# A change to a kernel

A Trainium2 kernel in raw Bass. Each change is traced through the code before it is run; then its result is given, and at the end why.

## The inputs

From the reference program:

~~~python
D_MODEL = 1024
BATCH = 1
SEQ = 512
DEPTH = 2
DEC_BATCH = 1
DEC_SEQ = 64
PAST_LEN = 1024
CHUNK = 64
N_MIXERS = 2
N_A = (DEPTH + 1) // 2
N_B = DEPTH // 2
SGU_CHUNK = 128
D_SGU = 2 * D_MODEL
SGU_GROUP_DIM = 128
SGU_GROUPS = D_SGU // SGU_GROUP_DIM
N_HEADS = 16
Q_LORA = 384
KV_LORA = 256
NOPE_DIM = 64
ROPE_DIM = 32
V_DIM = 64
QK_DIM = NOPE_DIM + ROPE_DIM
ATTN_SCALE = 1.0 / math.sqrt(QK_DIM)
ROPE_BASE = 10000.0
Q_BLOCK = 128
D_FF = 4 * D_MODEL
EPS = 1e-6
NEG_INF = -1e30
kernel_name = 'streaming_sgu_mla_hybrid_step'
_drawn_inputs = setup_inputs
def setup_inputs(seed: int = 0) -> dict:
    key = jax.random.key(seed)
    ks = jax.random.split(key, 24)
    def nrm(k, shape, scale):
        return jax.random.normal(k, shape, jnp.float32) * scale
    def gain(k, shape):
        return 1.0 + 0.1 * jax.random.normal(k, shape, jnp.float32)
    return {
        'x_prompt': nrm(ks[0], (BATCH, SEQ, D_MODEL), 1.0),
        'x_sample': nrm(ks[1], (DEC_BATCH, DEC_SEQ, D_MODEL), 1.0),
        'cache_kv_latent': nrm(ks[2], (N_B, DEC_BATCH, PAST_LEN, KV_LORA), 1.0),
        'cache_k_rope': nrm(ks[3], (N_B, DEC_BATCH, PAST_LEN, ROPE_DIM), 1.0),
        'mix_norm_g': gain(ks[4], (DEPTH, D_MODEL)),
        'mlp_norm_g': gain(ks[5], (DEPTH, D_MODEL)),
        'sgu_w_in': nrm(ks[6], (N_A, D_MODEL, 2 * D_SGU), D_MODEL ** -0.5),
        'sgu_norm_g': gain(ks[7], (N_A, D_SGU)),
        'sgu_w_s': nrm(ks[8], (N_A, SGU_GROUPS, SGU_CHUNK, SGU_CHUNK), 0.5 * SGU_CHUNK ** -0.5),
        'sgu_b_s': gain(ks[9], (N_A, SGU_GROUPS, SGU_CHUNK)),
        'sgu_w_out': nrm(ks[10], (N_A, D_SGU, D_MODEL), D_SGU ** -0.5),
        'mla_w_in': nrm(ks[11], (N_B, D_MODEL, Q_LORA + KV_LORA + ROPE_DIM), D_MODEL ** -0.5),
        'mla_q_norm_g': gain(ks[12], (N_B, Q_LORA)),
        'mla_kv_norm_g': gain(ks[13], (N_B, KV_LORA)),
        'mla_w_uq': nrm(ks[14], (N_B, Q_LORA, N_HEADS * QK_DIM), Q_LORA ** -0.5),
        'mla_w_ukv': nrm(ks[15], (N_B, KV_LORA, N_HEADS * (NOPE_DIM + V_DIM)), KV_LORA ** -0.5),
        'mla_q_nope_g': gain(ks[16], (N_B, NOPE_DIM)),
        'mla_q_rope_g': gain(ks[17], (N_B, ROPE_DIM)),
        'mla_k_nope_g': gain(ks[18], (N_B, NOPE_DIM)),
        'mla_k_rope_g': gain(ks[19], (N_B, ROPE_DIM)),
        'mla_w_o': nrm(ks[20], (N_B, N_HEADS * V_DIM, D_MODEL), (N_HEADS * V_DIM) ** -0.5),
        'mlp_w_up': nrm(ks[21], (DEPTH, D_MODEL, D_FF), D_MODEL ** -0.5),
        'mlp_w_down': nrm(ks[22], (DEPTH, D_FF, D_MODEL), D_FF ** -0.5),
    }
def setup_inputs(seed=0):
    import zlib
    import numpy as np
    out = dict(_drawn_inputs(seed))
    spreads = {}
    factors = {'cache_k_rope': 3.539,
     'mla_q_norm_g': 8.0,
     'mla_q_nope_g': 8.0,
     'mla_q_rope_g': 8.0,
     'mla_k_nope_g': 8.0}
    for name, (base, spread) in spreads.items():
        noise = np.random.default_rng([zlib.crc32(name.encode()), seed]).standard_normal(out[name].shape)
        drawn = base * np.exp(spread * noise) if base else spread * noise
        out[name] = jnp.asarray(drawn.astype(out[name].dtype))
    for name, factor in factors.items():
        out[name] = (out[name] * factor).astype(out[name].dtype)
    return out
~~~

## The kernel

This version passes the check below. Parts that the changes do not touch are left out, as marked.

~~~python
from contextlib import ExitStack
import numpy as np
import concourse.bass as bass
from concourse import mybir
F32 = mybir.dt.float32
F32R = mybir.dt.float32r
ALU = mybir.AluOpType
ACT = mybir.ActivationFunctionType
AX_X = mybir.AxisListType.X
P = 128
D = 1024
KD = D // P
SEQ, DEC, PAST = 512, 64, 1024
T = SEQ + DEC
TH = T // 2
NT = 5
# ... lines 17 to 21 left out
HEADS, NOPE, ROPE, VD = 16, 64, 32, 64
QK = NOPE + ROPE
QL, KL = 384, 256
KEYS = SEQ + PAST + DEC
# ... lines 26 to 30 left out
HG = 4
# ... lines 32 to 44 left out
PAIRS = 4
# ... lines 46 to 66 left out
PIECES, PV = [], []
# ... lines 68 to 75 left out
NP, NV = len(PIECES), len(PV)
# ... lines 77 to 141 left out
def build_trunk(nc, xt, gains, stream, ws, bs, sgu_gcol, sgu_grow, cache_ct, cache_krt, lat_g, q_nope_g,
                q_rope_g, k_nope_g, rope_cs, mask_rows, out_x, out_kv, out_kr, out_v):
    with ExitStack() as ctx:
# ... lines 145 to 160 left out
        kT = place("kT", [P, HG, KEYS], F32, a_at)
# ... lines 162 to 200 left out
        sq_sum = scratch("sq_sum", [P, T])
        act_t = scratch("act_t", [P, 2, T])
# ... lines 203 to 246 left out
        ps = ctx.enter_context(nc.psum_tensor("ps", [P, 8, 512], F32))
# ... lines 248 to 258 left out
        unit_done = sem_of("unit_done")
# ... lines 260 to 271 left out
        x_sq = sem_of("x_sq")
        first_sq = sem_of("first_sq")
        first_sq_added = sem_of("first_sq_added")
        sq_added = sem_of("sq_added")
# ... lines 276 to 307 left out
        lat_turned = sem_of("lat_turned")
        lat_hi = sem_of("lat_hi")
        lat_split = sem_of("lat_split")
        kr_turned = sem_of("kr_turned")
        kr_set = sem_of("kr_set")
# ... lines 313 to 388 left out
        def sample_at(pair, kt):
            if pair == 0:
                return kt * P
            return DEC + kt * P if kt < 8 else 0
# ... lines 393 to 399 stand in the diff
            if n == 0:
                return [(side[:, 0:DEC], SEQ, T)]
            if n == 1:
                return [(bank, 0, SEQ)]
            if n == 2:
                return [(side[:, 0:DEC], SEQ, T), (side[:, P:2 * P], 0, P)]
            return [(bank[:, P:SEQ], P, SEQ)]
        def latent_target(L):
            t = L % NT
# ... lines 409 to 411 left out
        def take_piece(eng, copy, p, g, piece_set):
            item, tiles = PIECES[p]
            w = len(tiles) * P
            eng.wait_ge(piece_turned, g * NP + (p + 1))
            if p >= DEEP:
                eng.wait_ge(pv_done, g * NV + (pv_of(p - DEEP) + 1))
            copy(turned[:, p % DEEP, 0:w], ps[:, PIECE_BANK + p % RING, 0:w]).then_inc(piece_set, 1)
# ... lines 419 to 424 left out
        def _(sp):
# ... lines 426 to 429 left out
            def plain(first, end, lows):
                for unit in range(first, end):
                    sp.wait_ge(split_lo, unit - first + lows + 1)
                    sp.dma_start(raw[:, unit % SLOTS, :], stream[unit]).then_inc(raw_loaded[unit % SLOTS], 16)
            def quarter(q, unit0, low0, dve_low0, last):
                for j in range(4, 12):
                    sp.wait_ge(split_lo, q * Q_LOW + (low0 - 4 + j - 3))
                    sp.dma_start(raw[:, j % SLOTS, :], stream[q * 16 + (unit0 + j)]).then_inc(raw_loaded[j % SLOTS], 16)
                for j in range(12, 16 if last else 20):
                    i = (j - 12) // 2
                    sp.wait_ge(split_lo, q * Q_LOW + (low0 + 4 + (i + 1) * len(POOL_LOW)))
                    sp.wait_ge(low_set, q * Q_DVE_LOW + (dve_low0 + (i + 1) * len(DVE_LOW)))
                    sp.dma_start(raw[:, j % SLOTS, :], stream[q * 16 + (unit0 + j)]).then_inc(raw_loaded[j % SLOTS], 16)
# ... lines 443 to 449 left out
        def _(pool):
# ... lines 451 to 462 left out
            def split(u, n, i, first=False, done_shift=0, high_shift=0):
                if not first:
# ... lines 465 to 467 left out
                    pool.wait_ge(unit_done, units)
                pool.wait_ge(raw_loaded[u], 16 if first else loads)
                nc.gpsimd.tensor_scalar(w_hi[:, u, :], raw[:, u, :], 1.0, 0.0, ALU.mult, ALU.add).then_inc(split_hi, 1)
# ... lines 471 to 475 left out
            nc.gpsimd.tensor_scalar(w_hi[:, 0, left], raw[:, 0, left], 1.0, 0.0, ALU.mult, ALU.add).then_inc(first_half, 1)
# ... lines 477 to 479 left out
            nc.gpsimd.tensor_scalar(w_hi[:, 0, right], raw[:, 0, right], 1.0, 0.0, ALU.mult, ALU.add).then_inc(split_hi, 1)
# ... lines 481 to 483 left out
            for u in range(1, SLOTS):
                split(u, u, 0, first=True)
            LATER = dict(done_shift=D_IN - U_IN, high_shift=-(U_IN - U_MLP0))
            with pool.Fori(1, U_MLP0 // SLOTS + 1, 1) as i:
                for u in range(SLOTS):
                    split(u, i * SLOTS + u, i)
            def low_unit(j, cast):
                u = j % SLOTS
# ... lines 492 to 510 stand in the diff
            def rope_products(tiles, rows):
                n = tiles.stop - tiles.start
                part = q_tok[0:rows, tiles, :, NOPE:QK]
                a, b = rope_a[0:rows, tiles], rope_b[0:rows, tiles]
                def table(which, lo, hi):
                    return cs_q[0:rows, which, tiles, lo:hi].unsqueeze(2).broadcast_to([rows, n, HG, hi - lo])
                h = ROPE // 2
                nc.gpsimd.tensor_tensor(a, part, table(0, 0, ROPE), ALU.mult).then_inc(q_step, 1)
                nc.gpsimd.tensor_tensor(b[:, :, :, 0:h], part[:, :, :, h:ROPE], table(1, 0, h),
# ... lines 520 to 522 left out
            with pool.Fori(0, NG, 1) as g:
# ... lines 524 to 531 left out
                for steps, tiles, rows in ((8, slice(0, 4), P), (11, slice(4, 5), DEC)):
                    rope_products(tiles, rows)
                    pool.wait_ge(q_step, g * 11 + steps)
                    nc.gpsimd.tensor_tensor(q_tok[0:rows, tiles, :, NOPE:QK], rope_a[0:rows, tiles],
                                            rope_b[0:rows, tiles], ALU.add).then_inc(q_ready, 1)
# ... lines 537 to 553 left out
        def _(pe):
# ... lines 555 to 559 left out
            def feature_tile(u, f, n, operand, ready, count, middle=None):
# ... lines 561 to 574 left out
                last.then_inc(unit_done, 1)
            H = (h_hi, h_lo)
            HID = (hid_hi, hid_lo)
            def norm_sums(s):
                if s == 0:
                    pe.wait_ge(first_sq_added, 2 * KD)
                else:
                    pe.wait_ge(sq_added, 9 * s + 1)
# ... lines 583 to 598 left out
            def token_chunk(chunk, parity, first_unit, width, between=None, h_count=None, tiles=None,
                            halves_apart=False, pack=False):
                for j in range(1 if h_count == 0 else 0, 4):
# ... lines 602 to 604 left out
                    for t in range(NT):
                        if j == 0:
# ... lines 607 to 610 left out
                            if tiles is not None and t in (0, 3):
                                pe.wait_ge(tile_read, tiles + (1 if t == 0 else 2))
# ... lines 613 to 643 left out
            last.then_inc(unit_done, 1)
            token_chunk(0, 0, 0, 512, h_count=0,
                        between={2: lambda: norm_sums(0)})
# ... lines 647 to 679 left out
            def product(i, p, op, bank, opens, ready):
                for k in range(PAIRS):
# ... lines 682 to 684 left out
                    out, first, last = ps[:, bank, 0:TH], opens and k == 0, k == PAIRS - 1
# ... lines 686 to 690 left out
                done.then_inc(unit_done, 1)
            def mlp(f0, l0, dve_l0, b0, h_count, s, spread_n):
# ... lines 693 to 729 left out
                with pe.Fori(1, 4, 1) as q:
# ... lines 731 to 735 left out
            def turn_latents(pieces):
                for L in pieces:
                    t = L % NT
# ... lines 739 to 754 stand in the diff
                for p in pieces:
                    pe.reg_mov(filled, g * pieces_by(p) + (p // 2 + 1))
                    pe.wait_ge(ident_set, 1)
                    pe.wait_ge(piece_set(p), filled)
                if waited:
                    pe.reg_mov(freed, g * NO + waited)
                    pe.wait_ge(ident_set, 1)
                    pe.wait_ge(out_read, freed)
                elif n == 0:
                    pe.reg_mov(freed, g * KT_N + KT_N)
                    pe.wait_ge(ident_set, 1)
                    pe.wait_ge(vals_set, freed)
                for m, kt in enumerate(PIECES[pieces[0]][1]):
                    for hh in range(2):
                        h = 2 * a + hh
                        to = slice(hh * VD, hh * VD + VD)
                        if kind == "prompt":
                            bank = SAMPLE_OUT if (a, blk) == (1, 0) else PROMPT_OUT
                            at = P if (a, blk) == (1, 0) else blk * P
                            last = nc.tensor.matmul(ps[to, bank, at:at + P], vals[:, kt, h * VD:(h + 1) * VD],
                                                    turned[:, pieces[hh] % DEEP, m * P:(m + 1) * P],
                                                    start=(kt == 0), stop=(kt == blk), skip_group_check=True)
                        else:
                            w = min(P, SKEYS - kt * P)
                            last = nc.tensor.matmul(ps[to, SAMPLE_OUT, 0:DEC], vals[0:w, 4 + kt, h * VD:(h + 1) * VD],
                                                    turned[0:w, pieces[0] % DEEP, m * P + hh * DEC:m * P + hh * DEC + DEC],
                                                    start=(kt == 0), stop=(kt == 8), skip_group_check=True)
                last.then_inc(pv_done, 1)
# ... lines 783 to 791 stand in the diff
                            pe.wait_ge(piece_odd, g * (NP - EVEN_PIECES))
                        last = three(ps[0:ROWS[t], q_bank(t), 0:HG * QK], cqT_hi[:, k, cols(t)], cqT_lo[:, k, cols(t)],
# ... lines 794 to 804 stand in the diff
                pe.wait_ge(split_lo, g * 4 + (L_GRP + 4))
                def turn_keys(j):
                    r = key_rows(j)
# ... lines 808 to 817 left out
                for j in range(KT_N):
# ... lines 819 to 822 left out
                    elif j == 3:
                        pe.wait_ge(q_read, g * NT + NT)
                    elif not first:
# ... lines 826 to 828 left out
                        last = three(ps[0:r, key_bank(j), :], cT_hi[:, k, keys], cT_lo[:, k, keys],
                                     w_hi[:, 3, w], w_lo[:, 3, w], k == 0, k == 1)
# ... lines 831 to 837 stand in the diff
                            out = ps[0:QK, 0, t * P:(t + 1) * P] if t < 4 else ps[0:QK, 1, 0:DEC]
                            last = nc.tensor.transpose(out, krr[0:rk, t, :], ident[0:rk, 0:rk])
                            if t >= 3:
# ... lines 841 to 847 stand in the diff
                            pe.reg_mov(freed, g * NT + (t - 1))
                        pe.wait_ge(ident_set, 1)
# ... lines 850 to 852 left out
                        for h in range(HG):
                            last = nc.tensor.transpose(ps[0:QK, t % 2, h * P:h * P + rq], q_tok[0:rq, t, h, :],
# ... lines 855 to 897 left out
                def turn(p):
                    item, tiles = PIECES[p]
# ... lines 900 to 943 left out
            def o_parts(ks, last=False):
# ... lines 945 to 949 left out
                if last:
                    done.then_inc(unit_done, 1)
# ... lines 952 to 964 left out
        def _(dve):
            def norm_stats(s):
                dve.wait_ge(stat_summed, s + 1)
                nc.vector.tensor_scalar(var_tok[:, 0:4], ps[:, STAT, 0:4], 1.0 / D, EPS, ALU.mult,
                                        ALU.add).then_inc(var_set, 1)
                nc.vector.tensor_scalar(var_tok[0:DEC, 4:5], ps[0:DEC, STAT, 4:5], 1.0 / D, EPS, ALU.mult,
                                        ALU.add).then_inc(var_set, 1)
# ... lines 972 to 980 left out
            def fold_samples(n, out, bank):
                width = out.shape[1]
                dve.wait_ge(fold_set, n + 1)
                nc.vector.tensor_tensor(out, ps[0:DEC, bank, 0:width], mixed[0:DEC, 0:width], ALU.add).then_inc(folded, 1)
            def clear_sums():
                nc.vector.memset(sq_sum[:], 0.0).then_inc(sq_added, 1)
            def low_part(m, s, nth=None):
                nth = m if nth is None else nth
                dve.wait_ge(h_hi_set, nth + (8 * s + 1))
                xm, hm, lm = x[:, ds(m, 1), :], h_hi[:, ds(m, 1), :], h_lo[:, ds(m, 1), :]
                nc.vector.scalar_tensor_tensor(out=lm, in0=xm, scalar=gains_sb[:, s, ds(m, 1)],
                                               in1=hm.bitcast(F32), op0=ALU.mult,
                                               op1=ALU.subtract).then_inc(h_ready, 1)
            def add_square(m, slot, s, nth=None):
                nth = m if nth is None else nth
                dve.wait_ge(x_sq, nth + (8 * s - 7))
                dve.wait_ge(sq_added, nth + (9 * s - 7))
# ... lines 998 to 1003 stand in the diff
            def next_operand(m, slot, s, nth=None):
                low_part(m, s, nth)
                add_square(m, slot, s, nth)
            def add_to_x(u, m, f, n):
                dve.wait_ge(unit_done, n + 1)
                dve.wait_ge(tile_read, f + 2)
                xm = x[:, ds(m, 1), :].rearrange("p o (n c) -> p (o n) c", n=2)
                nc.vector.tensor_tensor(xm, tile_psum(u % 2), xm, ALU.add).then_inc(tile_read, 1)
# ... lines 1012 to 1016 left out
            for n in range(2 * KD):
# ... lines 1018 to 1021 left out
                else:
                    dve.wait_ge(sq_added, 1)
                nc.vector.tensor_tensor(half, ps[:, 5 + n % 3, 0:TH], half, ALU.add).then_inc(first_sq_added, 1)
# ... lines 1025 to 1034 left out
            nc.vector.tensor_scalar(ss_v1[:], ss_v1[:], 1.0 / DS, EPS, ALU.mult, ALU.add).then_inc(rms_v_step, 1)
# ... lines 1036 to 1045 left out
            def gate(half):
                dve.wait_ge(half_loaded, half * 48 + 48)
                with dve.Fori(0, 2, 1) as i:
                    for u in range(4):
# ... lines 1050 to 1055 left out
                        dve.wait_ge(unit_done, f + (U_SGU + 1))
# ... lines 1057 to 1065 left out
                        nc.vector.scalar_tensor_tensor(
                            out=mixed[:, 0:SEQ].rearrange("p (c i) -> p c i", c=4),
                            in0=ps[:, b, :].rearrange("p (c i) -> p c i", c=4), scalar=sgu_g[:, ds(g, 1)],
                            in1=bias.broadcast_to([P, 4, P]), op0=ALU.mult, op1=ALU.add).then_inc(mix_read, 1)
                        nc.vector.scalar_tensor_tensor(
                            out=mixed[:, SEQ:T].unsqueeze(1), in0=ps[:, b + 1:b + 2, 0:DEC],
                            scalar=sgu_g[:, ds(g, 1)], in1=bias[:, :, 0:DEC], op0=ALU.mult,
                            op1=ALU.add).then_inc(mix_read, 1)
                        dve.wait_ge(u_set, g + 1)
                        dve.wait_ge(mix_read, g * 2 + 6)
                        nc.vector.tensor_tensor(mixed[:], mixed[:], act_t[:, slot, :], ALU.mult).then_inc(y_set, 1)
# ... lines 1077 to 1095 left out
            def mlp(f0, d0, unit0, l0, dve_l0, cast0, sum0, t0, b0, sq0, s, spread_n, last_s):
# ... lines 1097 to 1099 left out
                def add_weights(q, i, n):
# ... lines 1101 to 1105 left out
                    if n == 0:
                        dve.wait_ge(lifted, q * PAIRS + (sum0 // 4 + i + 1))
                        nc.vector.tensor_tensor(s1, s1, a22, ALU.add).then_inc(w_sum_set, 1)
# ... lines 1109 to 1122 left out
                def low_block(q, i, b):
                    dve.wait_ge(w_cast, q * Q_CAST + (cast0 + 4 + PRODUCTS * i + b + 1))
# ... lines 1125 to 1130 left out
                def up(q):
                    for j in range(8):
                        i, second = j // 2, j % 2
                        dve.wait_ge(unit_done, q * QUARTER + (d0 + j + 1))
# ... lines 1135 to 1166 left out
                def down(q, next_s=None):
                    for i in range(PAIRS):
# ... lines 1169 to 1171 left out
                        def add(p, m, cols, bank):
                            dve.wait_ge(unit_done, p0 + (p + 1))
                            dve.wait_ge(tile_read, e0 + p)
                            nc.vector.tensor_tensor(x[:, m, cols], ps[:, bank, 0:TH], x[:, m, cols],
                                                    ALU.add).then_inc(tile_read, 1)
# ... lines 1177 to 1179 left out
                        def end_sums(n):
                            if i + 1 < PAIRS:
                                add_weights(q, i + 1, n)
                        first, second = slice(0, TH), slice(TH, T)
                        if next_s is not None and i == 0:
                            clear_sums()
                        add(0, i + 4, second, Z)
                        if i == 0:
                            low_operand(q, PAIRS - 1, 2, slice(4, 7), slice(5, 8))
                        end_sums(2)
# ... lines 1190 to 1208 stand in the diff
                        dve.wait_ge(unit_done, p0 + 7)
                        dve.wait_ge(tile_read, e0 + 6)
                        nc.vector.tensor_tensor(halves(x[:, i + 4, :]),
                                                ps[:, X, 0:TH].unsqueeze(1).broadcast_to([P, 2, TH]),
                                                halves(x[:, i + 4, :]), ALU.add).then_inc(tile_read, 1)
                    if next_s is not None:
                        low_part(7, next_s, 7)
                        add_last_squares(next_s)
                with dve.Fori(0, 3, 1) as q:
# ... lines 1218 to 1224 left out
            nc.vector.memset(krr[:, :, 0:NOPE], 0.0).then_inc(krr_step, 1)
            nc.vector.scalar_tensor_tensor(out=gq_col[0:NOPE, :], in0=gq_col[0:NOPE, :], scalar=SCALE,
                                           in1=gk_col[0:NOPE, :], op0=ALU.mult, op1=ALU.mult).then_inc(gq_step, 1)
            nc.vector.memset(gq_col[NOPE:QK, :], SCALE).then_inc(gq_step, 1)
# ... lines 1229 to 1240 left out
            def norm_latents(which, steps, roots, sums_wanted):
                parts = [(0, QL), (QL, KL), (QL + KL, ROPE)]
                dve.wait_ge(ss_lat_set, sums_wanted)
                for w in which:
                    nc.vector.tensor_scalar(ss_lat[:, w, :], ss_lat[:, w, :], 1.0 / parts[w][1], EPS, ALU.mult,
                                            ALU.add).then_inc(lat_step, 1)
# ... lines 1247 to 1257 left out
                                                       op1=ALU.mult).then_inc(lat_ready, 1)
            def split_latents(pieces):
                for L in pieces:
# ... lines 1261 to 1269 stand in the diff
                dve.wait_ge(lat_ready, 3 * NT)
                for tiles, r in ((slice(0, 4), P), (slice(4, 5), DEC)):
                    k_in = lat[0:r, tiles, QL + KL:QL + KL + ROPE]
                    a, b = rope_a[0:r, tiles, 0, :], rope_b[0:r, tiles, 0, :]
                    nc.vector.tensor_tensor(a, k_in, cs_sb[0:r, 0, tiles, :], ALU.mult).then_inc(krr_step, 1)
                    nc.vector.tensor_tensor(b[:, :, 0:half], k_in[:, :, half:ROPE], cs_sb[0:r, 1, tiles, 0:half],
                                            ALU.mult).then_inc(krr_step, 1)
                    nc.vector.tensor_tensor(b[:, :, half:ROPE], k_in[:, :, 0:half], cs_sb[0:r, 1, tiles, half:ROPE],
                                            ALU.mult).then_inc(krr_step, 1)
                dve.wait_ge(krr_step, 7)
# ... lines 1280 to 1285 stand in the diff
            def low_out(n, g):
                kt = g * 2 + n // 2
                dve.wait_ge(out_hi, g * NO + (n + 1))
                for src, lo, hi in out_part(n):
                    last = nc.vector.tensor_tensor(hid_lo[:, ds(kt, 1), lo:hi], src.unsqueeze(1),
# ... lines 1291 to 1293 left out
            def head_group(g, first):
# ... lines 1295 to 1305 left out
                def query_step(n):
                    if n == 0:
                        dve.wait_ge(q_step_d, g * 9 + 5)
                        nc.vector.tensor_tensor(ss_q2[:], ss_q[:, :, :, 0], ss_q[:, :, :, 1],
                                                ALU.add).then_inc(q_step_d, 1)
                    elif n == 1:
                        dve.wait_ge(q_step_d, g * 9 + 6)
                        nc.vector.tensor_scalar(ss_q[:, :, :, 0:2], ss_q2[:].unsqueeze(3).broadcast_to([P, NT, HG, 2]),
                                                1.0 / NOPE, EPS, ALU.mult, ALU.add).then_inc(q_step_d, 1)
                        nc.vector.tensor_scalar(ss_q[:, :, :, 2], ss_q[:, :, :, 2], 1.0 / ROPE, EPS, ALU.mult,
                                                ALU.add).then_inc(q_step_d, 1)
# ... lines 1317 to 1322 left out
                def norm_keys(j):
# ... lines 1324 to 1327 left out
                    nc.vector.tensor_tensor(
                        k_norm[0:r, j % 3], ps[0:r, key_bank(j), 0:HG * NOPE].rearrange("p (h c) -> p h c", h=HG),
                        inv_k[0:r, j % 2].unsqueeze(2).broadcast_to([r, HG, NOPE]), ALU.mult).then_inc(k_ready, 1)
                def take_queries(t):
                    r = ROWS[t]
                    dve.wait_ge(q_turned, g * NT + (t + 1))
                    nc.vector.tensor_scalar(
                        qT[0:QK, :, cols(t)], ps[0:QK, t % 2, :].rearrange("p (h c) -> p h c", h=HG)[:, :, 0:r],
                        gq_col[0:QK, 0:1], None, ALU.mult).then_inc(qT_set, 1)
                for j in range(KT_N):
# ... lines 1338 to 1341 left out
                    nc.vector.reduce_sum(ss_k[0:r, j % 2], k_sq[0:r, j % 2].rearrange("p (h c) -> p h c", h=HG),
                                         AX_X).then_inc(k_summed, 1)
                    if j >= 1:
                        invert_key_roots(j - 1)
                        norm_keys(j - 1)
# ... lines 1347 to 1352 stand in the diff
                invert_key_roots(KT_N - 1)
                norm_keys(KT_N - 1)
# ... lines 1355 to 1393 left out
        def _(act):
# ... lines 1395 to 1401 left out
            def copy_low_half(bank, width):
                nc.scalar.copy(mixed[0:DEC, 0:width], ps[DEC:2 * DEC, bank, 0:width]).then_inc(fold_set, 1)
# ... lines 1404 to 1411 left out
            def square(m, slot, late=None):
                to = act_t[:, slot, :] if late is None else late_sq[:, late, :]
                nc.scalar.activation(to.unsqueeze(1), x[:, ds(m, 1), :], ACT.Square).then_inc(x_sq, 1)
# ... lines 1415 to 1420 left out
            def norm_take(n):
                act.wait_ge(rms_spread, n + 1)
                a, b = spread_banks(n)
                nc.scalar.copy(rms_bc[:, 0:SEQ], ps[:, a, :]).then_inc(rms_bc_set, 1)
                nc.scalar.copy(rms_bc[:, SEQ:T], ps[:, b, 0:DEC]).then_inc(rms_bc_set, 1)
# ... lines 1426 to 1442 left out
            nc.scalar.copy(h_pair[:, :, 0:DEC], h_hi[:, :, SEQ:T]).then_inc(pair_set, 1)
            act.wait_ge(h_ready, KD)
            nc.scalar.copy(h_pair[:, :, DEC:2 * DEC], h_lo[:, :, SEQ:T]).then_inc(pair_set, 1)
# ... lines 1446 to 1449 left out
            for c in range(4):
# ... lines 1451 to 1453 left out
                for t in (range(NT) if c == 3 else (3, 4, 0, 1, 2)):
# ... lines 1455 to 1457 left out
                    else:
                        act.wait_ge(unit_done, c * 4 + 4)
# ... lines 1460 to 1471 left out
            def gate(half):
                with act.Fori(0, 2, 1) as i:
                    for u in range(4):
# ... lines 1475 to 1477 left out
                        nc.scalar.activation(act_t[:, u % 2, :], act_t[:, u % 2, :], ACT.Gelu).then_inc(u_set, 1)
                        act.wait_ge(y_set, g + 1)
                        nc.scalar.copy(hid_hi[:, ds(m, 1), :], mixed[:].unsqueeze(1)).then_inc(hid_hi_set, 1)
# ... lines 1481 to 1493 left out
            def mlp(f0, d0, unit0, dve_l0, cast0, sum0, t0, b0, sq0, s, spread_n, last_s):
                norm_root(s)
                norm_take(spread_n)
                def cast_unit(q, j):
                    u = j % SLOTS
                    act.wait_ge(raw_loaded[u], q * 64 + loads_of(unit0 + j))
                    nc.scalar.copy(w_hi[:, u, :], raw[:, u, :]).then_inc(w_cast, 1)
                def cast_block(q, i, b):
# ... lines 1502 to 1506 left out
                    nc.scalar.copy(block_of(w_hi, b), factor(i, b)).then_inc(w_cast, 1)
                def lift(q, i):
# ... lines 1509 to 1512 left out
                    nc.scalar.copy(ps[:, S1_BANK, :], raw[:, slot, 0:512]).then_inc(lifted, 1)
                def cast_operand(i, ops, tmp):
                    nc.scalar.copy(op_hi[:, ops, i, :], hb[:, tmp, :]).then_inc(hid_hi_set, 1)
# ... lines 1516 to 1537 left out
                def down(q, next_s, to_come):
                    for i in range(PAIRS):
                        p0 = q * QUARTER + (d0 + 8 + PRODUCTS * i)
                        e0 = q * QUARTER + (f0 + 8 + PRODUCTS * i + 3)
                        for b in range(PRODUCTS):
                            if i + 1 < PAIRS:
                                act.wait_ge(unit_done, p0 + (b + 1))
                                cast_block(q, i + 1, b)
                                if b == 4 and i + 2 < PAIRS:
                                    lift(q, i + 2)
                            elif b in (1, 3, 5, 6) and to_come:
                                act.wait_ge(unit_done, p0 + (b + 1))
# ... lines 1550 to 1555 stand in the diff
                            act.wait_ge(stored, 16)
                            operand_and_square(i + 4, 1, next_s, i if i + 1 < PAIRS else None)
                        elif not to_come:
# ... lines 1559 to 1561 left out
                with act.Fori(0, 3, 1) as q:
# ... lines 1563 to 1570 left out
            for k in range(2):
                nc.scalar.copy(cT_hi[:, k, SEQ:SEQ + PAST], cache_raw[:, k, :]).then_inc(cache_hi, 1)
            norm_root(2)
            act.wait_ge(rms_set, 3)
            act.wait_ge(set_up, SETUPS)
            def take_latents(pieces):
                for L in pieces:
# ... lines 1578 to 1586 stand in the diff
                at, width = (0, QL) if c == 0 else (QL, KL + ROPE)
                for t in range(NT):
                    r = ROWS[t]
                    if t < NT - 1:
                        act.wait_ge(tok_done, 16 + 4 * c + t + 1)
                    else:
                        act.wait_ge(unit_done, D_IN + 4 * c + 4)
# ... lines 1594 to 1605 left out
            nc.scalar.activation(rms_lat[:, 1:3, :], ss_lat[:, 1:3, :], ACT.Sqrt).then_inc(rms_lat_set, 1)
            act.wait_ge(unit_done, D_GRP)
            act.dma_start(kT[NOPE:QK, :, SEQ:SEQ + PAST],
# ... lines 1609 to 1621 stand in the diff
                              lat[:, 0:4, QL:QL + KL]).then_inc(stored, 16)
                act.dma_start(out_kv[SEQ:T, :], lat[0:DEC, 4, QL:QL + KL]).then_inc(stored, 16)
                act.dma_start(out_kr[0:SEQ, :].rearrange("(t p) c -> p t c", p=P),
                              krr[:, 0:4, NOPE:QK]).then_inc(stored, 16)
                act.dma_start(out_kr[SEQ:T, :], krr[0:DEC, 4, NOPE:QK]).then_inc(stored, 16)
            def high_out(n, g):
                kt = g * 2 + n // 2
                act.wait_ge(stored, 16 * 5)
                act.wait_ge(pv_done, g * NV + ([PV.index(v) for v in PV if OUT_AFTER.get(v[:3], NO - 1) == n][-1] + 1))
# ... lines 1631 to 1633 left out
            def head_group(g, first):
# ... lines 1635 to 1638 left out
                for t in range(NT):
# ... lines 1640 to 1642 left out
                    else:
                        act.wait_ge(unit_done, g * 4 + (D_GRP + 3))
                    if t >= 2:
                        act.wait_ge(q_step_d, g * 9 + (t - 1))
                    nc.scalar.activation(q_sq[0:r, t % 2, :], ps[0:r, q_bank(t), 0:HG * QK], ACT.Square).then_inc(q_sq_set, 1)
                    nc.scalar.copy(q_tok[0:r, t].rearrange("p h c -> p (h c)"),
                                   ps[0:r, q_bank(t), 0:HG * QK]).then_inc(q_read, 1)
                def key_root(j):
                    act.wait_ge(k_summed, g * KT_N + (j + 1))
                    nc.scalar.activation(rms_k[:, j % 2], ss_k[:, j % 2], ACT.Sqrt, bias=eps_col[:, 0:1],
                                         scale=1.0 / NOPE).then_inc(rms_k_set, 1)
# ... lines 1654 to 1661 left out
                for j in range(KT_N):
# ... lines 1663 to 1666 left out
                    else:
                        act.wait_ge(unit_done, g * 4 + (D_GRP + 4))
                    if j >= 2:
                        act.wait_ge(k_summed, g * KT_N + (j - 1))
                    nc.scalar.activation(k_sq[0:r, j % 2, :], ps[0:r, b, 0:HG * NOPE], ACT.Square).then_inc(k_sq_set, 1)
                    if j >= 1:
                        key_root(j - 1)
                    nc.scalar.copy(vals[0:r, j, :], ps[0:r, b, HG * NOPE:512]).then_inc(vals_set, 1)
                    if j == 1:
                        act.wait_ge(q_step_d, g * 9 + 9)
                        nc.scalar.activation(rms_q[:], ss_q[:], ACT.Sqrt).then_inc(rms_q_set, 1)
# ... lines 1678 to 1684 stand in the diff
                    at = stat_of(i)
                    nc.scalar.activation(dst, src, ACT.Exp, bias=neg_max[:, at:at + 1],
                                         accum_out=sums[:, at:at + 1]).then_inc(probs_set, 1)
# ... lines 1688 to 1817 left out
~~~

## The check

Each version is built for the chip and then run in the instruction-level simulator with its race detector on. The run must end, and the outputs must be finite and agree with the reference within bounds. A version can fail by a data race, a semaphore race, a deadlock, NaN or inf, wrong values, a read of memory that it has not written, or a refusal by the build. The simulator fills memory that was never written with NaN and refuses most reads of bytes that still belong to an earlier tile. The race detector takes semaphore waits and drains, with what follows from them, as order. Queue order serves between TensorE's matmuls and transposes, except in the row-tile case below; on another engine it does not order a compute instruction's write after an earlier compute instruction's read, whatever the distance. It also counts as data races, when nothing orders them, two engines on one PSUM bank and 32-partition quadrant, reads included; two matmuls from different row tiles of one tiling mode into one bank and quadrant; and two Pool instructions in which different Q7 cores both read or both write the same 16 partitions, the cores being counted from each operand's start partition. A wait on an engine's compute instruction covers its earlier compute instructions. Most reads of SBUF or PSUM bytes last written under another tensor's name are refused, padding included.

## Change 1, to the kernel above

~~~diff
--- before.py
+++ after.py
@@ -393,7 +393,11 @@
         def q_bank(t):
             return (2, 3, 4, 0, 1)[t]
         def latent_bank(L):
-            return 2 + L % 3 if L < NT else 5 + (L - NT) % 3
+            return 2 + L % 3 if L < NT else 5 + (L - NT) // 2
+        def latent_col(L):
+            return 0 if L < NT else (L - NT) % 2 * 2 * P
+        def bank_mates(L):
+            return L + 1 if L < NT else min(2 * NT, L + 2 - (L - NT) % 2)
         def out_part(n):
             bank = ps[:, PROMPT_OUT, :]
             side = ps[:, SAMPLE_OUT, :]
@@ -492,19 +496,28 @@
                 pool.wait_ge(w_cast, cast)
                 nc.gpsimd.tensor_tensor(w_lo[:, u, :], raw[:, u, :], w_hi[:, u, :].bitcast(F32),
                                         ALU.subtract).then_inc(split_lo, 1)
-            def quarter(q, cast0, last):
+            def add_square(i, s):
+                pool.wait_ge(x_sq, 2 * i + (8 * s - 7))
+                pool.wait_ge(sq_added, i + (9 * s - 7))
+                nc.gpsimd.tensor_tensor(sq_sum[:], sq_sum[:], act_t[:, 0, :], ALU.add).then_inc(sq_added, 1)
+            def quarter(q, cast0, last, next_s=None):
                 for j in range(4):
                     low_unit(j, q * Q_CAST + (cast0 + j + 1))
                 for i in range(PAIRS):
+                    if next_s is not None and i >= 2:
+                        add_square(i - 2, next_s)
                     for b in POOL_LOW:
                         pool.wait_ge(w_cast, q * Q_CAST + (cast0 + 4 + PRODUCTS * i + b + 1))
                         nc.gpsimd.tensor_tensor(block_of(w_lo, b), factor(i, b), block_of(w_hi, b).bitcast(F32),
                                                 ALU.subtract).then_inc(split_lo, 1)
+                if next_s is not None:
+                    add_square(PAIRS - 2, next_s)
                 if not last:
                     for j in range(4):
                         low_unit(j, q * Q_CAST + (cast0 + 4 + PRODUCTS * PAIRS + j + 1))
-            with pool.Fori(0, 4, 1) as q:
+            with pool.Fori(0, 3, 1) as q:
                 quarter(q, 0, False)
+            quarter(3, 0, False, 2)
             with pool.Fori(U_IN // SLOTS + 1, U_GRP // SLOTS + 1, 1) as i:
                 for u in range(SLOTS):
                     split(u, i * SLOTS + u, i, **LATER)
@@ -739,16 +752,17 @@
                     r = ROWS[t]
                     n_k, at = (3, 0) if L < NT else (2, QL)
                     pe.wait_ge(lat_ready, L + 1)
-                    if L in (3, 4, 8, 9):
+                    if L in (3, 4):
                         pe.wait_ge(lat_split, L - 2)
+                    col = latent_col(L)
                     for k in range(n_k):
-                        last = nc.tensor.transpose(ps[:, latent_bank(L), k * P:k * P + r],
+                        last = nc.tensor.transpose(ps[:, latent_bank(L), col + k * P:col + k * P + r],
                                                    lat[0:r, t, at + k * P:at + (k + 1) * P], ident[0:r, 0:r])
                     last.then_inc(lat_turned, 1)
             token_chunk(4, 0, L_IN, QL, between={2: lambda: norm_sums(2)}, h_count=2 * KD, tiles=F_O, halves_apart=True)
             pe.wait_ge(var_set, 6)
             token_chunk(5, 1, L_IN + 4, KL + ROPE, halves_apart=True,
-                        between={1: lambda: turn_latents(range(0, 3)), 2: lambda: turn_latents(range(3, NT))})
+                        between={1: lambda: turn_latents(range(0, 2)), 2: lambda: turn_latents(range(2, NT))})
             def times_values(n, g):
                 kind, a, blk, pieces = PV[n]
                 waited = {("prompt", 1, 0): 1, ("prompt", 1, 1): 2}.get((kind, a, blk))
@@ -783,9 +797,11 @@
             def head_group(g, first):
                 if first:
                     pe.wait_ge(lat_split, NT)
-                for k in range(3):
+                everything = range(NT)
+                for k, tiles in ([(0, range(3)), (1, range(3)), (0, range(3, NT)), (1, range(3, NT)), (2, everything)] if first
+                                 else [(k, everything) for k in range(3)]):
                     pe.wait_ge(split_lo, g * 4 + (L_GRP + k + 1))
-                    for t in range(NT):
+                    for t in tiles:
                         if first and k == 0 and t == 3:
                             pe.wait_ge(tok_read, 10 + 30)
                         elif k == 0 and t == 1 and not first:
@@ -794,11 +810,12 @@
                                      w_hi[:, k, 0:HG * QK], w_lo[:, k, 0:HG * QK], k == 0, k == 2)
                         if k == 2 and t < NT - 1:
                             last.then_inc(q_done, 1)
-                    last.then_inc(unit_done, 1)
-                    if k == 1 and first:
-                        turn_latents(range(NT, 2 * NT))
-                    elif k == 0 and not first:
-                        times_values(NV - 1, g - 1)
+                    if NT - 1 in tiles:
+                        last.then_inc(unit_done, 1)
+                        if k == 1 and first:
+                            turn_latents(range(NT, 2 * NT))
+                        elif k == 0 and not first:
+                            times_values(NV - 1, g - 1)
                 if first:
                     pe.wait_ge(lat_split, 2 * NT)
                     pe.wait_ge(cache_split, 2)
@@ -831,7 +848,7 @@
                     last.then_inc(kv_done if j < KT_N - 1 else unit_done, 1)
                     if j >= 3:
                         turn_keys(j - 3)
-                    if first and j == 4:
+                    if first and j == 3:
                         pe.wait_ge(krr_step, 9)
                         for t in range(NT):
                             rk = ROWS[t]
@@ -841,7 +858,7 @@
                                 last.then_inc(kr_turned, 1)
                     for t in turns_behind(j):
                         if first and t == 0:
-                            pe.wait_ge(kr_set, 2)
+                            pe.wait_ge(kr_set, HG + 1)
                         rq = ROWS[t]
                         pe.reg_mov(filled, g * 2 + (1 if t < 4 else 2))
                         if t >= 2:
@@ -998,6 +1015,8 @@
                 nc.vector.tensor_tensor(sq_sum[:], sq_sum[:], act_t[:, slot, :], ALU.add).then_inc(sq_added, 1)
             def add_last_squares(s):
                 dve.wait_ge(x_sq, 8 * s)
+                dve.wait_ge(sq_added, 9 * s - 7 + PAIRS - 1)
+                nc.vector.tensor_tensor(sq_sum[:], sq_sum[:], act_t[:, 0, :], ALU.add).then_inc(sq_added, 1)
                 for n, sq in enumerate((late_sq[:, 0, :], late_sq[:, 1, :], late_sq[:, 2, :], act_t[:, 1, :])):
                     dve.wait_ge(sq_added, 9 * s - 7 + PAIRS + n)
                     nc.vector.tensor_tensor(sq_sum[:], sq_sum[:], sq, ALU.add).then_inc(sq_added, 1)
@@ -1190,19 +1209,16 @@
                         add(1, i, first, X)
                         if i + 1 < PAIRS:
                             low_block(q, i + 1, DVE_LOW[0])
-                        if next_s is not None and i:
-                            low_part(i + 3, next_s, 2 * i - 1)
                         add(2, i, first, Y)
                         end_sums(3)
                         add(3, i, second, Z)
                         add(4, i, second, X)
+                        if next_s is not None and i:
+                            low_part(i + 3, next_s, 2 * i - 1)
                         begin_sums(0)
                         add(5, i + 4, first, Y)
                         if next_s is not None:
                             low_part(i, next_s, 2 * i)
-                            dve.wait_ge(x_sq, 2 * i + (8 * next_s - 7))
-                            dve.wait_ge(sq_added, i + (9 * next_s - 7))
-                            nc.vector.tensor_tensor(sq_sum[:], sq_sum[:], act_t[:, 0, :], ALU.add).then_inc(sq_added, 1)
                         if i + 1 < PAIRS:
                             low_block(q, i + 1, DVE_LOW[1])
                         begin_sums(1)
@@ -1261,9 +1277,10 @@
                     r = ROWS[L % NT]
                     hi, lo, at = latent_target(L)
                     n_k = 3 if L < NT else 2
-                    dve.wait_ge(lat_hi, L + 1)
+                    col = latent_col(L)
+                    dve.wait_ge(lat_hi, bank_mates(L))
                     nc.vector.tensor_tensor(lo[:, :, at:at + r],
-                                            ps[:, latent_bank(L), 0:n_k * P].rearrange(
+                                            ps[:, latent_bank(L), col:col + n_k * P].rearrange(
                                                 "p (k c) -> p k c", k=n_k)[:, :, 0:r],
                                             hi[:, :, at:at + r].bitcast(F32), ALU.subtract).then_inc(lat_split, 1)
             def rotate_rope_key():
@@ -1280,6 +1297,13 @@
                 for tiles, r in ((slice(0, 4), P), (slice(4, 5), DEC)):
                     nc.vector.tensor_tensor(krr[0:r, tiles, NOPE:QK], rope_a[0:r, tiles, 0, :],
                                             rope_b[0:r, tiles, 0, :], ALU.add).then_inc(krr_step, 1)
+            def take_rope_key(h):
+                dve.wait_ge(kr_turned, 1)
+                nc.vector.tensor_copy(kT[NOPE:QK, h:h + 1, 0:SEQ], ps[NOPE:QK, 0:1, :]).then_inc(kr_set, 1)
+                if h == HG - 1:
+                    dve.wait_ge(kr_turned, 2)
+                    nc.vector.tensor_copy(kT[NOPE:QK, :, SEQ + PAST:KEYS],
+                                          ps[NOPE:QK, 1:2, 0:DEC].broadcast_to([ROPE, HG, DEC])).then_inc(kr_set, 1)
             norm_latents((0,), 0, 1, NT)
             split_latents(range(0, NT))
             norm_latents((1, 2), 2, 2, 3 * NT)
@@ -1347,6 +1371,8 @@
                     else:
                         for n in range(3):
                             query_step(n)
+                    if first and 4 <= j < 4 + HG:
+                        take_rope_key(j - 4)
                     for t in turns_behind(j):
                         if t < 4:
                             take_queries(t)
@@ -1550,6 +1576,7 @@
                                 cast_unit(q, 16 + b // 2)
                             if next_s is not None and b == 4:
                                 act.wait_ge(tile_read, e0 + 4)
+                                act.wait_ge(sq_added, i + (9 * next_s - 7))
                                 operand_and_square(i, 0, next_s)
                         if next_s is not None:
                             act.wait_ge(tile_read, e0 + 6)
@@ -1578,9 +1605,10 @@
                     r = ROWS[L % NT]
                     hi, lo, at = latent_target(L)
                     n_k = 3 if L < NT else 2
-                    act.wait_ge(lat_turned, L + 1)
+                    col = latent_col(L)
+                    act.wait_ge(lat_turned, bank_mates(L))
                     nc.scalar.copy(hi[:, :, at:at + r],
-                                   ps[:, latent_bank(L), 0:n_k * P].rearrange(
+                                   ps[:, latent_bank(L), col:col + n_k * P].rearrange(
                                        "p (k c) -> p k c", k=n_k)[:, :, 0:r]).then_inc(lat_hi, 1)
             parts = [(0, QL), (QL, KL), (QL + KL, ROPE)]
             for c in range(2):
@@ -1609,13 +1637,7 @@
                           cache_krt.unsqueeze(1).broadcast_to([ROPE, HG, PAST])).then_inc(rows_loaded, 16)
             act.dma_start(kT[QK:QK + 1, :, 0:SEQ], mask_rows[0:1]).then_inc(rows_loaded, 16)
             act.dma_start(qT[QK:QK + 1, :, 0:SEQ], mask_rows[1:2]).then_inc(rows_loaded, 16)
-            def take_rope_key():
-                act.wait_ge(kr_turned, 1)
-                nc.scalar.copy(kT[NOPE:QK, :, 0:SEQ],
-                               ps[NOPE:QK, 0:1, :].broadcast_to([ROPE, HG, SEQ])).then_inc(kr_set, 1)
-                act.wait_ge(kr_turned, 2)
-                nc.scalar.copy(kT[NOPE:QK, :, SEQ + PAST:KEYS],
-                               ps[NOPE:QK, 1:2, 0:DEC].broadcast_to([ROPE, HG, DEC])).then_inc(kr_set, 1)
+            def store_latents():
                 act.wait_ge(lat_ready, 3 * NT)
                 act.wait_ge(krr_step, 9)
                 act.dma_start(out_kv[0:SEQ, :].rearrange("(t p) c -> p t c", p=P),
@@ -1678,7 +1700,7 @@
                     if j >= 3:
                         take_keys(j - 3)
                     if first and j == 5:
-                        take_rope_key()
+                        store_latents()
                 key_root(KT_N - 1)
                 def exponentials(i, dst, src):
                     act.wait_ge(max_set, g * NI + (i + 1))
~~~

### Trace

**Step 1. Hunks in order.**
- `latent_bank`, `latent_col`, `bank_mates`: second-batch latents (L = 5..9) sit two to a bank in banks 5..7.
- Pool `quarter`: takes three of the square sums (`sq_sum`, `act_t[:, 0]`, `x_sq`, `sq_added`); the fourth trip is peeled as `quarter(3, 0, False, 2)`.
- PE `turn_latents`: column offset, waits for L = 8, 9 dropped; first batch cut 2+3.
- PE `head_group`: first group runs k = 0, 1 on tiles 0..2, then tiles 3..4, then k = 2.
- PE rope-key transposes at j = 3 rather than 4; query turn waits `kr_set` 5.
- DVE `add_last_squares` gains slot 0; `down` loses its add and moves one `low_part`.
- DVE `split_latents` and ACT `take_latents`: new columns and waits.
- Rope-key copy moves from ACT to DVE, one head per j = 4..7.
- ACT `down` waits `sq_added`; `take_rope_key` becomes `store_latents`.

**Step 2. Latent banks.** L=5: bank 5, col 0, mates min(10, 7) = 7. L=6: bank 5, col 256, mates 8-1 = 7. L=7: bank 6, mates 9. L=8: bank 6, col 256, mates 10-1 = 9. L=9: bank 7, col 0, mates min(10, 11) = 10. The widest column is 256 + 256 = 512, exactly one bank.

Can PE write L=6 while ACT reads L=5? `act.wait_ge(lat_turned, bank_mates(L))` needs 7, so both transposes are finished. Can DVE read L=5 while ACT copies L=6? `dve.wait_ge(lat_hi, bank_mates(L))` needs 7, so ACT has left the bank. The Trainium skill's PSUM page makes any two engines on one bank and quadrant a collision, reads included; these waits keep them apart. No cycle arises: ACT copies 5 and 6 without waiting on `lat_split`.

Two transposes in one bank do not accumulate, so clearing of `has_written` does no harm. The dropped waits for 8 and 9 guarded reuse of banks 5 and 6 by different trips, which no longer occurs.

**Step 3. First batch.** L=3 reuses bank 2 and waits `lat_split` 1 (L=0 gone); L=4 waits 2. L=2 moves to the second `between`, in bank 4, which the earlier call already wrote at that point. PE at L=3 needs DVE's split of L=0, which needs only turn 0. No loop of waits.

**Step 4. First head group.** The list gives (0, 0..2), (1, 0..2), (0, 3..4), (1, 3..4), (2, all). `if NT - 1 in tiles` is true three times, so `unit_done` still rises by three, in order k = 0, 1, 2, each after all of that unit's tiles. Banks are 2, 3, 4, 0, 1: each bank sees k = 0, 1, 2 in order, with start at k = 0. The `tok_read` 40 wait stands before the first write of bank 0 and before `turn_latents(range(NT, 2 * NT))`.

Does waiting for k = 1's split before finishing k = 0 hang? Slot 1 is freed by an earlier chunk's unit, not by k = 0, so no.

**Step 5. Count of sq_added for s = 2.** After s = 1 it is 10; the clear gives 11. Pool add 0 waits 11 and makes 12; add 1 waits 12, makes 13; add 2 waits 13, makes 14. DVE waits 9·2-7+3 = 14, makes 15; the four late adds wait 15..18 and end at 19 = 9s+1, what `norm_sums` wants. Every increment is gated on the previous one, so two engines incrementing the semaphore leave no ambiguity. Pool's own read-after-write on `sq_sum` also has a semaphore, which the GPSIMD page demands only across cores.

`x_sq`: slot-0 square i is number 9 + 2i; Pool waits 9, 11, 13. These match.

**Step 6. act_t slot 0 overwritten while Pool still reads?** ACT waits `i + (9 * next_s - 7)`: i=0 wants 11, i=1 wants 12 (add 0 done), i=3 wants 14 (add 2 done). The overwrite is closed. DVE reads the fourth square after `x_sq` 16.

**Step 7. Cycle between ACT, Pool, PE, DVE?** Pool runs low 0, low 1, add 0, low 2, add 1, low 3, add 2. Add 0 needs ACT's square in down trip 0; PE's trip 0 needs only lows of trip 0. ACT trip 1 wants 12, from add 0, before which Pool needs casts made in trip 0. ACT trip 2 wants 13, after low 2, cast in trip 1. ACT trip 3 wants 14, after low 3, cast in trip 2. Each dependency points backward. The final `low_unit` casts follow in ACT's trip 3, after add 2 has been released. `quarter(3, ...)` passes an integer where the loop variable stood, and `split_lo` counts are unchanged.

**Step 8. Moved low_part and removed DVE wait.** `h_ready` keeps its order: 2i-1, then 2i. `low_part(i + 3)` reads tile i+3, made in trip i-1, and still waits `h_hi_set`; its move after `add(4)` releases ACT's `tile_read` wait sooner. The removed `x_sq` wait existed only under `next_s`; quarters 0..2 ran the surrounding sum and low-block lines without it, so it did not carry their order.

**Step 9. Rope key on PE at j = 3.** Banks 0 and 1 held queries 3 and 4. The branch `elif j == 3: pe.wait_ge(q_read, g * NT + NT)` waits for all five ACT copies, and the squares precede them. The transposes follow that wait, so banks 0 and 1 are free of queries. `krr_step` 9 comes from `rotate_rope_key`, whose call is not printed; before DVE's key loop it cannot block. The banks of `turn_keys` and `key_bank` are also unprinted.

**Step 10. Rope key on DVE.** At j=4, h=0 copies `[32, 1, 512]` from bank 0, partitions 64..95, to `kT`; j=7 does h=3 and then waits `kr_turned` 2 for the sample part. Five increments meet `kr_set` ≥ HG + 1 = 5 before PE writes bank 0 for query 0. `kr_turned` rises first at t = 3, so bank 0 is complete, and bank 1 is written while DVE reads bank 0: different banks. PSUM to SBUF fp32 is legal on VectorE with one input. Score matmuls follow PE's `kr_set` wait.

Could PE wait for 5 before feeding DVE's j = 7? DVE at 7 needs PE's product 7, so query 0 must be turned at j ≥ 7. `turns_behind` is left out; this cannot be closed. Five turns in 13 key steps, sharing banks 0 and 1, fit the last steps, but that is not shown.

**Step 11. store_latents.** It keeps waits `lat_ready` 15 and `krr_step` 9, and makes four stores; with one earlier, `stored` reaches 80 as `high_out` wants. No loss there.

**Step 12. Weighing.** No printed line yields a fault. The riskiest new access is ACT's rewrite of `act_t[:, 0]` against Pool's read, closed by `act.wait_ge(sq_added, i + (9 * next_s - 7))`. The remaining doubt is a deadlock if `turns_behind` yields tile 0 before j = 7. The forecast is a pass.

Verdict before the run: it passes the check (chance of passing: 79 in 100).

### Result

The version passed the check. It also gave the right result on a Trainium2 chip.

## Why change 1 passed

A near version failed with a data race:

~~~text
RaceCondition: Single-core race (core 0)
WRITE(act_t_79) without proper synchronization with prior op READ(act_t_79) which is Pool instruction #219, but this WRITE is only synchronized with Pool instructions through #218.
Prior Instruction I-841 :  PL TensorTensor wait:S[sq_added]>=10 out=[dt.float32@sq_sum_78_set:[[576, 128], [1, 576]]] in=[dt.float32@sq_sum_78_set:[[576, 128], [1, 576]], dt.float32@act_t_79_set:[[1152, 128], [1, 576]]] op=AluOpType.add  update:S[sq_added]++1
Current Instruction I-11368 : ACT Activation out=[dt.float32@act_t_79_set:[[1152, 128], [1, 576]]] in=[dt.float32@x_49_set+576:[[4608, 128], [1, 576]], 0, 1, 0] func=ActivationFunctionType.Square  update:S[x_sq]++1
~~~

From that version to this one:

~~~diff
--- before.py
+++ after.py
@@ -499,5 +499,5 @@
             def add_square(i, s):
                 pool.wait_ge(x_sq, 2 * i + (8 * s - 7))
-                pool.wait_ge(sq_added, i + (9 * s - 8))
+                pool.wait_ge(sq_added, i + (9 * s - 7))
                 nc.gpsimd.tensor_tensor(sq_sum[:], sq_sum[:], act_t[:, 0, :], ALU.add).then_inc(sq_added, 1)
             def quarter(q, cast0, last, next_s=None):
@@ -1016,5 +1016,5 @@
             def add_last_squares(s):
                 dve.wait_ge(x_sq, 8 * s)
-                dve.wait_ge(sq_added, 9 * s - 8 + PAIRS - 1)
+                dve.wait_ge(sq_added, 9 * s - 7 + PAIRS - 1)
                 nc.vector.tensor_tensor(sq_sum[:], sq_sum[:], act_t[:, 0, :], ALU.add).then_inc(sq_added, 1)
                 for n, sq in enumerate((late_sq[:, 0, :], late_sq[:, 1, :], late_sq[:, 2, :], act_t[:, 1, :])):
@@ -1577,5 +1577,5 @@
                             if next_s is not None and b == 4:
                                 act.wait_ge(tile_read, e0 + 4)
-                                act.wait_ge(sq_added, i + (9 * next_s - 8))
+                                act.wait_ge(sq_added, i + (9 * next_s - 7))
                                 operand_and_square(i, 0, next_s)
                         if next_s is not None:
~~~

The most fragile place is slot 0 of `act_t`, which ACT rewrites in every trip while Pool now reads it. The deciding rule comes from the code and the message: ACT's rewrite is safe only if its `sq_added` threshold cannot be met without Pool's earlier add.

The s = 1 sums end at 10 (`9 * s + 1`), and `clear_sums` makes 11. Pool's adds then wait 11, 12, 13 and make 12, 13, 14. In ACT, `act.wait_ge(sq_added, i + (9 * next_s - 7))` asks for 11, 12, 13, 14, so trip i = 1 needs 12, which only add 0 produces. DVE's added sum waits 14 and continues the chain to 19.

The near version used `- 8`. ACT at i = 1 then asked for 11, which the clear alone supplies: 10 was already standing, and the clear makes 11 without add 0. The message shows this. I-841 is Pool's add with `S[sq_added]>=10`, the i = 0 add; the unordered ACT Square reads `x_49_set+576`, tile 1, so i = 1, and is covered only through Pool #218, one short of #219. With 10, this wait alone no longer put Pool's add behind the clear; its `x_sq` wait still did, through ACT's wait on `tile_read`, which DVE raises after the clear. The other two edited waits restore the same count.

The trace in hindsight. The forecast was right. Steps 5 and 6 decided it: the clear makes 11, and ACT's i = 1 wait of 12 needs Pool's add 0.

Step 3 is false: "bank 4, which the earlier call already wrote at that point". The earlier call is now `range(0, 2)`, which writes banks 2 and 3; L = 2 is the first latent in bank 4.

Step 4's "Slot 1 is freed by an earlier chunk's unit" rested on lines left out, as did step 9's place for `rotate_rope_key`. Step 10 left `turns_behind` open; the pass settles that no deadlock arises there.

To carry over. When part of a chain of sums moves to another engine on a shared counting semaphore, recount the value after the clear and check that the buffer's next writer waits for a count that the clear alone cannot supply.
